# Attention score correction matmuls widened to all 128 partitions, with persistent zero-padded K-residual tiles and a resized stack tag

A Trainium2 kernel in Tile, reviewed for correctness before it was run.

## The reference

~~~python
import math
import jax, jax.numpy as jnp
from jax import lax
import numpy as np
D_MODEL = 1024
BATCH = 1
SEQ = 512
DEPTH = 2
DIFF_HEADS = 4
DIFF_HEAD_DIM = 64
DIFF_WIDTH = DIFF_HEADS * 2 * DIFF_HEAD_DIM
SB_HEADS = 8
SB_HEAD_DIM = 64
SB_WIDTH = SB_HEADS * SB_HEAD_DIM
IN_COLS = 3 * DIFF_WIDTH + 3 * SB_WIDTH + 2 * D_MODEL
FFN_HIDDEN = -(-(8 * D_MODEL) // (3 * 256)) * 256
Q_BLOCK = 128
ROPE_THETA = 10000.0
NORM_EPS = 1e-6
kernel_name = "hybrid_diffattn_stickbreaking_gated"
def rms_norm(x, g):
    xf = x.astype(jnp.float32)
    y = xf * lax.rsqrt(jnp.mean(xf * xf, axis=-1, keepdims=True) + NORM_EPS)
    return (y * g.astype(jnp.float32)).astype(x.dtype)
def rope_tables(seq, dim):
    pos = jnp.arange(seq, dtype=jnp.float32)
    inv = ROPE_THETA ** (-jnp.arange(0, dim, 2, dtype=jnp.float32) / dim)
    ang = pos[:, None] * inv[None, :]
    return jnp.cos(ang), jnp.sin(ang)
def apply_rope(t, cos, sin):
    c = cos[None, :, None, :].astype(t.dtype)
    s = sin[None, :, None, :].astype(t.dtype)
    t1, t2 = jnp.split(t, 2, axis=-1)
    return jnp.concatenate([t1 * c - t2 * s, t2 * c + t1 * s], axis=-1)
def to_blocks(t):
    b, h, s, d = t.shape
    return t.reshape(b, h, s // Q_BLOCK, Q_BLOCK, d).transpose(2, 0, 1, 3, 4)
def from_blocks(o):
    nb, b, h, q, dv = o.shape
    return o.transpose(1, 0, 3, 2, 4).reshape(b, nb * q, h, dv)
def diff_attention(q1, q2, k1, k2, v, lam):
    s_len = k1.shape[2]
    kpos = jnp.arange(s_len)
    qpos_blocks = kpos.reshape(-1, Q_BLOCK)
    scale = DIFF_HEAD_DIM ** -0.5
    def block(args):
        qb1, qb2, qpos = args
        mask = kpos[None, :] <= qpos[:, None]
        def probs(qb, k):
            sc = jnp.einsum('bhqd,bhkd->bhqk', qb, k).astype(jnp.float32) * scale
            sc = jnp.where(mask, sc, -jnp.inf)
            return jax.nn.softmax(sc, axis=-1)
        w = probs(qb1, k1) - lam * probs(qb2, k2)
        return jnp.einsum('bhqk,bhkd->bhqd', w.astype(v.dtype), v)
    o = lax.map(block, (to_blocks(q1), to_blocks(q2), qpos_blocks))
    return from_blocks(o)
def stick_breaking_attention(q, k, v):
    s_len = k.shape[2]
    kpos = jnp.arange(s_len)
    qpos_blocks = kpos.reshape(-1, Q_BLOCK)
    scale = SB_HEAD_DIM ** -0.5
    def block(args):
        qb, qpos = args
        mask = kpos[None, :] < qpos[:, None]
        z = jnp.einsum('bhqd,bhkd->bhqk', qb, k).astype(jnp.float32) * scale
        log_beta = jax.nn.log_sigmoid(z)
        log_rem = jnp.where(mask, jax.nn.log_sigmoid(-z), 0.0)
        key_axis = log_rem.ndim - 1
        after = lax.cumsum(log_rem, axis=key_axis, reverse=True) - log_rem
        a = jnp.where(mask, jnp.exp(log_beta + after), 0.0)
        return jnp.einsum('bhqk,bhkd->bhqd', a.astype(v.dtype), v)
    o = lax.map(block, (to_blocks(q), qpos_blocks))
    return from_blocks(o)
def hybrid_layer(x, cos, sin, layer, g_attn, w_in, b_gate, lam_p, subln, w_o_diff, w_o_sb,
                 w_out, g_ffn, w_ffn_in, w_ffn_out):
    b, s, _ = x.shape
    h = rms_norm(x, g_attn)
    proj = h @ w_in
    offs = np.cumsum([DIFF_WIDTH, DIFF_WIDTH, DIFF_WIDTH, SB_WIDTH, SB_WIDTH, SB_WIDTH]).tolist()
    dq, dk, dv, sq, sk, sv, gates = jnp.split(proj, offs, axis=-1)
    dq = apply_rope(dq.reshape(b, s, 2 * DIFF_HEADS, DIFF_HEAD_DIM), cos, sin)
    dk = apply_rope(dk.reshape(b, s, 2 * DIFF_HEADS, DIFF_HEAD_DIM), cos, sin)
    dq = dq.reshape(b, s, DIFF_HEADS, 2, DIFF_HEAD_DIM).transpose(3, 0, 2, 1, 4)
    dk = dk.reshape(b, s, DIFF_HEADS, 2, DIFF_HEAD_DIM).transpose(3, 0, 2, 1, 4)
    dv = dv.reshape(b, s, DIFF_HEADS, 2 * DIFF_HEAD_DIM).transpose(0, 2, 1, 3)
    lam_init = 0.8 - 0.6 * math.exp(-0.3 * layer)
    lp = lam_p.astype(jnp.float32)
    lam = jnp.exp(jnp.sum(lp[0] * lp[1])) - jnp.exp(jnp.sum(lp[2] * lp[3])) + lam_init
    o_diff = diff_attention(dq[0], dq[1], dk[0], dk[1], dv, lam)
    o_diff = (rms_norm(o_diff, subln) * (1.0 - lam_init)).reshape(b, s, DIFF_WIDTH)
    sq = sq.reshape(b, s, SB_HEADS, SB_HEAD_DIM).transpose(0, 2, 1, 3)
    sk = sk.reshape(b, s, SB_HEADS, SB_HEAD_DIM).transpose(0, 2, 1, 3)
    sv = sv.reshape(b, s, SB_HEADS, SB_HEAD_DIM).transpose(0, 2, 1, 3)
    o_sb = stick_breaking_attention(sq, sk, sv).reshape(b, s, SB_WIDTH)
    g_diff, g_sb = jnp.split(jax.nn.sigmoid(gates + b_gate), 2, axis=-1)
    merged = g_diff * (o_diff @ w_o_diff) + g_sb * (o_sb @ w_o_sb)
    x = x + merged @ w_out
    h2 = rms_norm(x, g_ffn)
    gate, up = jnp.split(h2 @ w_ffn_in, 2, axis=-1)
    return x + (jax.nn.silu(gate) * up) @ w_ffn_out
def setup_inputs(seed: int = 0) -> dict:
    key = jax.random.key(seed)
    ks = jax.random.split(key, 14)
    f32 = jnp.float32
    nrm = lambda k, shape, scale: jax.random.normal(k, shape, f32) * scale
    return {
        "x": nrm(ks[0], (BATCH, SEQ, D_MODEL), 1.0),
        "norm_attn": 1.0 + nrm(ks[1], (DEPTH, D_MODEL), 0.02),
        "w_in": nrm(ks[2], (DEPTH, D_MODEL, IN_COLS), D_MODEL ** -0.5),
        "b_gate": nrm(ks[3], (DEPTH, 2 * D_MODEL), 0.02),
        "diff_lambda": nrm(ks[4], (DEPTH, 4, DIFF_HEAD_DIM), 0.1),
        "diff_subln": 1.0 + nrm(ks[5], (DEPTH, 2 * DIFF_HEAD_DIM), 0.02),
        "w_o_diff": nrm(ks[6], (DEPTH, DIFF_WIDTH, D_MODEL), DIFF_WIDTH ** -0.5),
        "w_o_sb": nrm(ks[7], (DEPTH, SB_WIDTH, D_MODEL), SB_WIDTH ** -0.5),
        "w_out": nrm(ks[8], (DEPTH, D_MODEL, D_MODEL), D_MODEL ** -0.5),
        "norm_ffn": 1.0 + nrm(ks[9], (DEPTH, D_MODEL), 0.02),
        "w_ffn_in": nrm(ks[10], (DEPTH, D_MODEL, 2 * FFN_HIDDEN), D_MODEL ** -0.5),
        "w_ffn_out": nrm(ks[11], (DEPTH, FFN_HIDDEN, D_MODEL), FFN_HIDDEN ** -0.5),
        "norm_final": 1.0 + nrm(ks[12], (D_MODEL,), 0.02),
    }
def reference(x, norm_attn, w_in, b_gate, diff_lambda, diff_subln, w_o_diff, w_o_sb, w_out,
              norm_ffn, w_ffn_in, w_ffn_out, norm_final):
    cos, sin = rope_tables(x.shape[1], DIFF_HEAD_DIM)
    for layer in range(DEPTH):
        x = hybrid_layer(x, cos, sin, layer, norm_attn[layer], w_in[layer], b_gate[layer],
                         diff_lambda[layer], diff_subln[layer], w_o_diff[layer], w_o_sb[layer],
                         w_out[layer], norm_ffn[layer], w_ffn_in[layer], w_ffn_out[layer])
    return rms_norm(x, norm_final)
_drawn_inputs = setup_inputs
def setup_inputs(seed=0):
    import zlib
    import numpy as np
    out = dict(_drawn_inputs(seed))
    spreads = {}
    factors = {'b_gate': 8.0, 'diff_subln': 4.787, 'norm_ffn': 2.958, 'norm_final': 2.889}
    for name, (base, spread) in spreads.items():
        noise = np.random.default_rng([zlib.crc32(name.encode()), seed]).standard_normal(out[name].shape)
        drawn = base * np.exp(spread * noise) if base else spread * noise
        out[name] = __import__('jax').numpy.asarray(drawn.astype(out[name].dtype))
    for name, factor in factors.items():
        out[name] = (out[name] * factor).astype(out[name].dtype)
    return out
~~~

## The kernel before

This version passed the check below.

~~~python
import math
from contextlib import ExitStack
import concourse.bass as bass
from concourse import mybir
from concourse._compat import with_exitstack
from concourse.masks import make_identity
F32 = mybir.dt.float32
F32R = mybir.dt.float32r
BF16 = mybir.dt.bfloat16
AF = mybir.ActivationFunctionType
ALU = mybir.AluOpType
AX = mybir.AxisListType
P = 128
DEPTH = 2
S = 512
D = 1024
KT = D // P
HID = 2816
NH = HID // P
EPS = 1e-6
NEG = -1.0e30
SEG = {0: (0, 0, 0, 128), 2: (0, 128, 128, 384), 3: (1, 0, 512, 512), 1: (2, 0, 1024, 256)}
BANKS = ((0, 512), (512, 512), (1024, 256))
TSEG = {0: (0, 0, 0), 1: (1, 0, 512), 3: (1, 384, 896), 2: (2, 0, 1024)}
C_NA, C_NF, C_NL, C_BG, C_SL, C_LP = 0, 16, 32, 40, 72, 74
BUFS = dict(mx=4, sm=4, blk=12, tmp=5, stk=8, v=3, wk=4, wT=3)
BANK_BUFS = dict(mm=3, at=5)
W_BUFS, W_AHEAD = 4, 2
GATES_IN_BLK = 4
FILL = (3, 3, 3, 3, 4, 4, 4, 4)
LAG = 2
def f32(ap):
    return ap.bitcast(F32)
@with_exitstack
def trunk(ctx: ExitStack, tc, xT, par, tab, scn, msk, w_in, w_o, w_out, w_fi, w_fo, out):
    nc = tc.nc
    cst = ctx.enter_context(tc.tile_pool(name="cst", bufs=1))
    wp = ctx.enter_context(tc.tile_pool(name="wp", bufs=3))
    hp = ctx.enter_context(tc.tile_pool(name="hp", bufs=8))
    rp = ctx.enter_context(tc.tile_pool(name="rp", bufs=2))
    psm = ctx.enter_context(tc.tile_pool(name="psm", bufs=3, space=bass.MemoryType.PSUM))
    def bank(tag, name):
        return psm.tile([P, 512], F32, name=name, tag=tag, bufs=BANK_BUFS[tag])
    UNITS = [("s", i) for i in range(4)] + [("d", i) for i in range(4)]
    def unit_groups(u):
        kind, i = u
        return [("in", c + i) for c in ((4, 0, 8) if kind == "d" else (16, 12, 20))]
    GATES = []
    for m in range(8):
        GATES += [("in", 24 + 8 + m), ("in", 24 + m)]
    layer_order = list(unit_groups(UNITS[0]))
    slots = []
    gi = 0
    for n in range(8):
        g = unit_groups(UNITS[n + 1]) if n < 7 else []
        while len(g) < FILL[n] and gi < len(GATES):
            g.append(GATES[gi])
            gi += 1
        slots.append(g)
        layer_order += g
    TAIL0 = GATES[gi:]
    layer_order += TAIL0
    layer_order += [("o", m) for m in range(8)] + [("out", m) for m in range(8)]
    layer_order += [("fi", j) for j in range(2 * NH)]
    layer_order += [("fo", m, c) for m in range(8) for c in range(3)]
    stream = [(l,) + k for l in range(DEPTH) for k in layer_order]
    def w_src(k):
        l, kind, i = k[:3]
        if kind == "fo":
            c0, c1 = k[3] * 1024, min(k[3] * 1024 + 1024, HID)
            return w_fo[l, i][:, c0:c1]
        return {"in": w_in, "o": w_o, "out": w_out, "fi": w_fi}[kind][l, i]
    ready = []
    state = {"next": 0}
    def w_pieces(*steps):
        n = state["next"]
        state["next"] = n + 1
        src = w_src(stream[n])
        cols = src.shape[1]
        raw = wp.tile([P, 1024], F32, name=f"wr{n}", tag="wr", bufs=2)
        hi = wp.tile([P, 1024], F32R, name=f"wh{n}", tag="wh", bufs=W_BUFS)
        lo = wp.tile([P, 1024], F32R, name=f"wl{n}", tag="wl", bufs=W_BUFS)
        ready.append((stream[n], hi, lo))
        at = 0
        for n_cols in steps:
            c = slice(at, min(at + n_cols, cols))
            at = c.stop
            nc.sync.dma_start(out=raw[:, c], in_=src[:, c])
            nc.scalar.copy(out=hi[:, c], in_=raw[:, c])
            eng = nc.gpsimd if stream[n][1] == "in" and n % 4 == 0 else nc.vector
            eng.tensor_tensor(out=lo[:, c], in0=raw[:, c], in1=f32(hi[:, c]), op=ALU.subtract)
            yield
    def w_prefetch():
        for _ in w_pieces(1024):
            pass
    def w_get(*key):
        while len(ready) <= W_AHEAD and state["next"] < len(stream):
            w_prefetch()
        k, hi, lo = ready.pop(0)
        assert k == key, (k, key)
        return hi, lo
    pt = cst.tile([P, C_LP], F32, name="pt")
    nc.scalar.dma_start(out=pt, in_=par[:, :C_LP])
    ident = cst.tile([P, P], F32, name="ident")
    make_identity(nc, ident)
    ones_d = cst.tile([P, P], F32, name="ones_d")
    nc.vector.memset(ones_d, 1.0 / D)
    ones_v = cst.tile([P, P], F32R, name="ones_v")
    nc.vector.tensor_scalar(out=ones_v, in0=ones_d, scalar1=D / 128.0, scalar2=None, op0=ALU.mult)
    eps = cst.tile([P, 1], F32, name="eps")
    nc.vector.memset(eps, EPS)
    warm = bank("mm", "warm")
    for i in range(9):
        nc.tensor.matmul(warm[:, :P], ones_d, ones_d, start=True, stop=True)
    xs = []
    for k in range(KT):
        xs.append(cst.tile([P, S], F32, name=f"x{k}"))
    def rsqrt_of(make, ms, name):
        y, t = make(f"y{name}"), make(f"t{name}")
        nc.scalar.activation(out=y, in_=ms, func=AF.Ln, bias=eps[:, 0:1])
        state["exp"] = nc.scalar.activation(out=y, in_=y, func=AF.Exp, scale=-0.5)
        nc.vector.scalar_tensor_tensor(out=t, in0=y, scalar=-0.5, in1=y, op0=ALU.mult, op1=ALU.mult)
        nc.vector.scalar_tensor_tensor(out=t, in0=ms, scalar=EPS, in1=t, op0=ALU.add, op1=ALU.mult)
        nc.vector.scalar_tensor_tensor(out=y, in0=t, scalar=1.5, in1=y, op0=ALU.add, op1=ALU.mult)
        return y
    class Norm:
        def __init__(self, gcol, name, split=True):
            self.g, self.name, self.split = gcol, name, split
            self.h = []
            self.acc = rp.tile([P, S], F32, name=f"acc{name}", tag="acc", bufs=1)
        def feed(self, k, square=True):
            x = xs[k]
            if self.split:
                g = pt[:, self.g + k:self.g + k + 1]
                hi = hp.tile([P, S], F32R, name=f"hh{self.name}{k}", tag="hh")
                lo = hp.tile([P, S], F32R, name=f"hl{self.name}{k}", tag="hl")
                nc.scalar.activation(out=hi, in_=x, func=AF.Copy, scale=g)
                nc.vector.scalar_tensor_tensor(out=lo, in0=x, scalar=g, in1=f32(hi), op0=ALU.mult, op1=ALU.subtract)
                self.h.append((hi, lo))
            if square:
                self.square(k)
        def square(self, k):
            x = xs[k]
            if k == 0:
                nc.scalar.activation(out=self.acc, in_=x, func=AF.Square)
            else:
                sq = rp.tile([P, S], F32, name=f"sq{self.name}{k}", tag="sq", bufs=1)
                nc.scalar.activation(out=sq, in_=x, func=AF.Square)
                eng = nc.vector if k >= 6 else nc.gpsimd
                eng.tensor_tensor(out=self.acc, in0=self.acc, in1=sq, op=ALU.add)
        def finish(self):
            b = bank("at", f"ms{self.name}")
            nc.tensor.matmul(b, ones_d, self.acc, start=True, stop=True)
            return rsqrt_of(lambda n: rp.tile([P, S], F32, name=n, tag="r"), b, self.name)
    def mm(dst, key, rhs, first=True, last=True):
        hi, lo = w_get(*key)
        mm_tiles(dst, hi, lo, rhs, first, last)
    def mm_tiles(dst, hi, lo, rhs, first, last, c0=0):
        n = len(rhs)
        for k in range(n):
            rh, rl = rhs[k]
            c = slice((c0 + k) * P, (c0 + k + 1) * P)
            nc.tensor.matmul(dst, hi[:, c], rh, start=first and k == 0, stop=False)
            nc.tensor.matmul(dst, lo[:, c], rh, start=False, stop=False)
            nc.tensor.matmul(dst, hi[:, c], rl, start=False, stop=last and k == n - 1)
    def table(name, after=None):
        if after is None:
            return nc.scalar.preload_act_table_set(name)
        with tc.issue_after(after.ins):
            return nc.scalar.preload_act_table_set(name)
    LNEXP = "natural_log_exp_and_others"
    table(LNEXP)
    nrm = Norm(C_NA, "a0")
    pieces = [w_pieces(128, 384, 512), w_pieces(512, 512), w_pieces(1024)]
    for k in range(KT):
        for p in {0: (0,), 1: (0, 1), 2: (2,), 4: (0,), 5: (1,)}.get(k, ()):
            next(pieces[p])
        nc.sync.dma_start(out=xs[k], in_=xT[k])
        nrm.feed(k, square=False)
    for g in pieces:
        for _ in g:
            pass
    for k in range(KT):
        nrm.square(k)
    mk = cst.tile([P, 2, P], F32, name="mk")
    nc.sync.dma_start(out=mk, in_=msk)
    lam = cst.tile([P, DEPTH], F32, name="lam")
    gsub = cst.tile([P, DEPTH], F32, name="gsub")
    lctx = ExitStack()
    lcst = lctx.enter_context(tc.tile_pool(name="lcst", bufs=1))
    lpt = lcst.tile([P, DEPTH, 2, 2, 64], F32, name="lpt")
    nc.sync.dma_start(out=lpt.rearrange("p l a b d -> p (l a b d)"), in_=par[:, C_LP:])
    lpp = lcst.tile([P, DEPTH, 2, 64], F32, name="lpp")
    lps = lcst.tile([P, DEPTH, 2], F32, name="lps")
    for l in range(DEPTH):
        nc.vector.tensor_tensor(out=lpp[:, l], in0=lpt[:, l, :, 0], in1=lpt[:, l, :, 1], op=ALU.mult)
        nc.vector.tensor_reduce(out=lps[:, l], in_=lpp[:, l], axis=AX.X, op=ALU.add)
        nc.scalar.activation(out=lps[:, l], in_=lps[:, l], func=AF.Exp)
        li = 0.8 - 0.6 * math.exp(-0.3 * l)
        nc.vector.scalar_tensor_tensor(out=lam[:, l:l + 1], in0=lps[:, l, 1:2], scalar=-li,
                                       in1=lps[:, l, 0:1], op0=ALU.add, op1=ALU.subtract)
        nc.vector.tensor_scalar(out=gsub[:, l:l + 1], in0=pt[:, C_SL + l:C_SL + l + 1],
                                scalar1=1.0 - li, scalar2=None, op0=ALU.mult)
    msf = lcst.tile([P, 1280], F32, name="msf")
    nc.sync.dma_start(out=msf, in_=scn)
    msc = cst.tile([P, 1280], BF16, name="msc")
    nc.gpsimd.tensor_copy(out=msc, in_=msf)
    lctx.close()
    free_tags = ["mm", "mm", "at", "mm", "at", "at", "at", "at"]
    fcount = [0]
    def fbank(name):
        t = free_tags[fcount[0] % len(free_tags)]
        fcount[0] += 1
        return bank(t, name)
    for l in range(DEPTH):
        h = nrm.h
        with ExitStack() as ac:
            u0 = unit_groups(UNITS[0])
            b0 = [bank("at", f"p0{i}_{l}") for i in range(3)]
            w0 = [w_get(l, *key) for key in u0]
            for k in range(KT):
                for b, (hi, lo) in zip(b0, w0):
                    mm_tiles(b, hi, lo, h[k:k + 1], k == 0, k == KT - 1, k)
            r = nrm.finish()
            table("sigmoid_and_others", state["exp"])
            ap_ = ac.enter_context(tc.tile_pool(name=f"att{l}", bufs=1))
            def T(tag, name, shape=(P, S), dt=F32):
                return ap_.tile(list(shape), dt, name=f"{name}_{l}", tag=tag, bufs=BUFS.get(tag, 1))
            def blk(name, dt=F32):
                return T("blk", name, dt=dt)
            def tmp(name, dt=F32):
                return T("tmp", name, dt=dt)
            cs = T("cs", "cs", (P, 2, S))
            nc.sync.dma_start(out=cs, in_=tab)
            nc.vector.tensor_tensor(out=cs[:, 0], in0=cs[:, 0], in1=r, op=ALU.mult)
            nc.vector.tensor_tensor(out=cs[:, 1], in0=cs[:, 1], in1=r, op=ALU.mult)
            gates = {}
            pair = [None]
            TAIL = list(TAIL0)
            def gate_group(key):
                b = bank("mm", f"pg{key[1]}_{l}")
                mm(b, (l,) + key, h)
                j = key[1] - 24
                n = len(gates)
                if n < GATES_IN_BLK:
                    t = blk(f"gt{j}")
                elif n < GATES_IN_BLK + BUFS["stk"]:
                    t = T("stk", f"gt{j}")
                else:
                    q = (n - GATES_IN_BLK - BUFS["stk"]) % 2
                    if q == 0:
                        pair[0] = T("wk", f"gt{j}", (P, 1280))
                    t = pair[0][:, q * S:q * S + S]
                nc.vector.tensor_tensor(out=t, in0=b, in1=r, op=ALU.mult)
                gates[j] = t
            class Unit:
                def __init__(self, u):
                    self.kind, self.i = u
                    self.n = f"{self.kind}{self.i}"
                    self.done = 0
                def scaled(self, b, name):
                    t = tmp(name)
                    nc.vector.tensor_tensor(out=t, in0=b, in1=r, op=ALU.mult)
                    return t
                def rope(self, b, name):
                    u = tmp(name + "u")
                    t = tmp(name)
                    us = tmp(name + "s")
                    nc.scalar.copy(out=us, in_=b)
                    nc.gpsimd.tensor_tensor(out=u, in0=us, in1=cs[:, 1], op=ALU.mult)
                    nc.vector.tensor_tensor(out=t, in0=us, in1=cs[:, 0], op=ALU.mult)
                    for a in range(4):
                        o = a ^ 1
                        nc.sync.dma_start(out=us[o * 32:o * 32 + 32, :], in_=u[a * 32:a * 32 + 32, :])
                    nc.gpsimd.tensor_tensor(out=t, in0=t, in1=us, op=ALU.add)
                    return t
                def group(self, key, b=None):
                    which = self.done
                    self.done += 1
                    if b is None:
                        b = bank("mm", f"p{self.n}{which}_{l}")
                        mm(b, (l,) + key, h)
                    if which < 2:
                        t = (self.rope if self.kind == "d" else self.scaled)(b, f"{'kq'[which]}n{self.n}")
                        (self.stack_k if which == 0 else self.stack_q)(t)
                    else:
                        self.value(self.scaled(b, f"vn{self.n}"))
                def stk(self, name):
                    return T("stk", name + self.n, dt=F32R)
                def stack_k(self, t):
                    ka, kb, kl = self.stk("ka"), self.stk("kb"), self.stk("kl")
                    nc.scalar.copy(out=ka[0:64], in_=t[0:64])
                    nc.scalar.copy(out=kb[64:128], in_=t[64:128])
                    nc.vector.tensor_copy(out=ka[64:128], in_=t[0:64])
                    nc.vector.tensor_copy(out=kb[0:64], in_=t[64:128])
                    nc.vector.tensor_tensor(out=kl[0:64], in0=t[0:64], in1=f32(ka[0:64]), op=ALU.subtract)
                    nc.vector.tensor_tensor(out=kl[64:128], in0=t[64:128], in1=f32(kb[64:128]), op=ALU.subtract)
                    self.k = (ka, kb, kl)
                def stack_q(self, t):
                    qa, qb = self.stk("qa"), self.stk("qb")
                    nc.scalar.copy(out=qa[0:64], in_=t[0:64])
                    nc.scalar.copy(out=qb[64:128], in_=t[64:128])
                    nc.gpsimd.tensor_tensor(out=qa[64:128], in0=t[0:64], in1=f32(qa[0:64]), op=ALU.subtract)
                    nc.gpsimd.tensor_tensor(out=qb[0:64], in0=t[64:128], in1=f32(qb[64:128]), op=ALU.subtract)
                    self.q = (qa, qb)
                def value(self, t):
                    b = bank("at", f"vt{self.n}_{l}")
                    for i in range(4):
                        nc.tensor.transpose(b[:, i * P:(i + 1) * P], t[:, i * P:(i + 1) * P], ident)
                    v = T("v", f"v{self.n}", (P, 2, 4, P), F32R)
                    if self.kind == "d":
                        vb = v.rearrange("p a t d -> p a (t d)")
                        nc.scalar.copy(out=vb[:, 0], in_=b)
                        nc.vector.tensor_tensor(out=vb[:, 1], in0=b, in1=f32(vb[:, 0]), op=ALU.subtract)
                    else:
                        bv = b.rearrange("p (t c d) -> p t c d", t=4, c=2)
                        for c in range(2):
                            hs, ls = (slice(0, 64), slice(64, 128))[::1 - 2 * c]
                            nc.scalar.copy(out=v[:, c, :, hs], in_=bv[:, :, c])
                            nc.vector.tensor_tensor(out=v[:, c, :, ls], in0=bv[:, :, c], in1=f32(v[:, c, :, hs]),
                                                    op=ALU.subtract)
                    self.v = v
                def scores(self, c):
                    ka, kl = self.k[c], self.k[2]
                    qs = self.q[c]
                    hs = slice(c * 64, c * 64 + 64)
                    bs = [bank("at", f"s{self.n}{c}{i}_{l}") for i in range(3)]
                    for qb in (0, 2, 3, 1):
                        bi, c0, _, n = SEG[qb]
                        qc = slice(qb * P, qb * P + P)
                        dst = bs[bi][:, c0:c0 + n]
                        nc.tensor.matmul(dst, qs[:, qc], ka[:, 0:n], start=True, stop=False)
                        nc.tensor.matmul(dst, qs[hs, qc], kl[hs, 0:n], start=False, stop=True)
                    return bs
                def transposed(self, w, name):
                    bs = [bank("at", f"t{name}{i}_{l}") for i in range(3)]
                    hi = T("wT", "th" + name, (P, 1280), F32R)
                    lo = T("wT", "tl" + name, (P, 1280), F32R)
                    for i, kbs in enumerate(((0,), (1, 3), (2,))):
                        for kb in kbs:
                            _, c0, _ = TSEG[kb]
                            for qb in range(kb, 4):
                                _, _, s0, _ = SEG[qb]
                                nc.tensor.transpose(bs[i][:, c0 + (qb - kb) * P:c0 + (qb - kb + 1) * P],
                                                    w[:, s0 + kb * P:s0 + (kb + 1) * P], ident)
                        o, n = BANKS[i]
                        nc.scalar.copy(out=hi[:, o:o + n], in_=bs[i][:, :n])
                        nc.vector.tensor_tensor(out=lo[:, o:o + n], in0=bs[i][:, :n], in1=f32(hi[:, o:o + n]),
                                                op=ALU.subtract)
                    return hi, lo
            class SB(Unit):
                def maps(self, c):
                    name = f"{self.n}{c}"
                    bs = self.scores(c)
                    e = T("wk", "e" + name, (P, 1280))
                    z = T("wk", "z" + name, (P, 1280))
                    for i, (o, n) in enumerate(BANKS):
                        nc.scalar.activation(out=e[:, o:o + n], in_=bs[i][:, :n], func=AF.Sigmoid, scale=-0.125)
                    for i, (o, n) in enumerate(BANKS):
                        state["sig"] = nc.scalar.activation(out=z[:, o:o + n], in_=bs[i][:, :n], func=AF.Sigmoid,
                                                            scale=0.125)
                    for o in (0, 384, 896, 1152):
                        d = z[:, o:o + P]
                        nc.gpsimd.tensor_tensor(out=d, in0=d, in1=mk[:, 1], op=ALU.mult)
                    nc.vector.tensor_tensor_scan(out=e[:, ::-1], data0=e[:, ::-1], data1=msc[:, ::-1], initial=1.0,
                                                 op0=ALU.mult, op1=ALU.max)
                    nc.gpsimd.tensor_tensor(out=z[:, 0:1279], in0=z[:, 0:1279], in1=e[:, 1:1280], op=ALU.mult)
                    return z
                def mix(self, c, a):
                    name = f"{self.n}{c}"
                    hi, lo = self.transposed(a, name)
                    b = bank("at", f"av{name}_{l}")
                    for kb in range(4):
                        _, _, o = TSEG[kb]
                        n = S - kb * P
                        st = self.v[:, c, kb]
                        nc.tensor.matmul(b[:, kb * P:], st, hi[:, o:o + n], start=kb == 0, stop=False)
                        nc.tensor.matmul(b[:, kb * P:], st, lo[:, o:o + n], start=False, stop=kb == 3)
                    if c == 0:
                        self.o = blk("o" + self.n)
                    hs, ls = (slice(0, 64), slice(64, 128))[::1 - 2 * c]
                    nc.scalar.copy(out=self.o[hs], in_=b[ls])
                    nc.vector.tensor_tensor(out=self.o[hs], in0=b[hs], in1=self.o[hs], op=ALU.add)
                def first(self, c):
                    self.a = getattr(self, "a", {})
                    self.a[c] = self.maps(c)
                def second(self, c):
                    self.mix(c, self.a[c])
            class Diff(Unit):
                def maps(self, c):
                    name = f"{self.n}{c}"
                    bs = self.scores(c)
                    p = T("wk", "p" + name, (P, 1280))
                    mx = T("mx", "mx" + name, (P, 4))
                    sm = T("sm", "sm" + name, (P, 4))
                    for qb in (0, 2, 3, 1):
                        bi, c0, s0, n = SEG[qb]
                        d = bs[bi][:, c0 + n - P:c0 + n]
                        nc.vector.tensor_tensor(out=d, in0=d, in1=mk[:, 0], op=ALU.add)
                        nc.vector.tensor_reduce(out=mx[:, qb:qb + 1], in_=bs[bi][:, c0:c0 + n], axis=AX.X, op=ALU.max)
                    nc.vector.tensor_scalar(out=mx, in0=mx, scalar1=-0.125, scalar2=None, op0=ALU.mult)
                    for qb in (0, 2, 3, 1):
                        bi, c0, s0, n = SEG[qb]
                        with tc.issue_after(state["tab"].ins):
                            nc.scalar.activation(out=p[:, s0:s0 + n], in_=bs[bi][:, c0:c0 + n], func=AF.Exp,
                                                 scale=0.125, bias=mx[:, qb:qb + 1], accum_out=sm[:, qb:qb + 1])
                    nc.vector.reciprocal(out=sm, in_=sm)
                    if c == 1:
                        nc.vector.tensor_scalar(out=sm, in0=sm, scalar1=lam[:, l:l + 1], scalar2=None, op0=ALU.mult)
                    else:
                        for qb in (0, 2, 3, 1):
                            bi, c0, s0, n = SEG[qb]
                            nc.gpsimd.tensor_scalar(out=p[:, s0:s0 + n], in0=p[:, s0:s0 + n],
                                                    scalar1=sm[:, qb:qb + 1], scalar2=None, op0=ALU.mult)
                    return p, sm
                def mix(self, m1, m2):
                    (p1, _), (p2, s2) = m1, m2
                    for qb in (0, 2, 3, 1):
                        bi, c0, s0, n = SEG[qb]
                        nc.vector.scalar_tensor_tensor(out=p1[:, s0:s0 + n], in0=p2[:, s0:s0 + n],
                                                       scalar=s2[:, qb:qb + 1], in1=p1[:, s0:s0 + n],
                                                       op0=ALU.mult, op1=ALU.add)
                    hi, lo = self.transposed(p1, self.n)
                    b = bank("at", f"av{self.n}_{l}")
                    for kb in range(4):
                        _, _, o = TSEG[kb]
                        n = S - kb * P
                        vh, vl = self.v[:, 0, kb], self.v[:, 1, kb]
                        nc.tensor.matmul(b[:, kb * P:], vh, hi[:, o:o + n], start=kb == 0, stop=False)
                        nc.tensor.matmul(b[:, kb * P:], vh, lo[:, o:o + n], start=False, stop=False)
                        nc.tensor.matmul(b[:, kb * P:], vl, hi[:, o:o + n], start=False, stop=kb == 3)
                    self.o = blk("o" + self.n)
                    o = tmp("of" + self.n)
                    sq = tmp("os" + self.n)
                    nc.scalar.copy(out=o, in_=b)
                    nc.scalar.activation(out=sq, in_=b, func=AF.Square)
                    ms = bank("at", f"om{self.n}_{l}")
                    sqh = tmp("oh" + self.n, F32R)
                    sql = tmp("ol" + self.n, F32R)
                    nc.scalar.activation(out=sqh, in_=b, func=AF.Square)
                    nc.vector.tensor_tensor(out=sql, in0=sq, in1=f32(sqh), op=ALU.subtract)
                    nc.tensor.matmul(ms, ones_v, sqh, start=True, stop=False)
                    nc.tensor.matmul(ms, ones_v, sql, start=False, stop=True)
                    y = rsqrt_of(tmp, ms, f"o{self.n}")
                    nc.vector.scalar_tensor_tensor(out=self.o, in0=o, scalar=gsub[:, l:l + 1], in1=y,
                                                   op0=ALU.mult, op1=ALU.mult)
                def first(self, c):
                    self.m = getattr(self, "m", {})
                    self.m[c] = self.maps(c)
                def second(self, c):
                    if c == 1:
                        self.mix(self.m[0], self.m[1])
            units = [(SB if u[0] == "s" else Diff)(u) for u in UNITS]
            for key, b in zip(u0, b0):
                units[0].group(key, b)
            def fill(key):
                n = sum(u.done == 3 for u in units)
                if n < 8 and key in unit_groups(UNITS[n]):
                    units[n].group(key)
                else:
                    gate_group(key)
            for i in range(16 + LAG):
                g = []
                if i < 16:
                    g = slots[i // 2]
                    hf = (len(g) + 1) // 2
                    g = g[:hf] if i % 2 == 0 else g[hf:]
                if i < 16:
                    units[i // 2].first(i % 2)
                    if i == 7:
                        state["tab"] = table(LNEXP, state["sig"])
                else:
                    g = [TAIL.pop(0)] if TAIL else []
                for key in g[:1]:
                    fill(key)
                if i >= LAG:
                    units[(i - LAG) // 2].second((i - LAG) % 2)
                for key in g[1:]:
                    fill(key)
            for key in TAIL:
                fill(key)
            def parts(t, hi, lo):
                nc.scalar.copy(out=hi, in_=t)
                nc.vector.tensor_tensor(out=lo, in0=t, in1=f32(hi), op=ALU.subtract)
                return hi, lo
            os_, od_ = [], []
            for dst, us in ((os_, units[:4]), (od_, units[4:])):
                for u in us:
                    dst.append(parts(u.o, hp.tile([P, S], F32R, name=f"oh{u.n}_{l}", tag="hh"),
                                     hp.tile([P, S], F32R, name=f"ol{u.n}_{l}", tag="hl")))
            merged = []
            for m in range(8):
                hi, lo = w_get(l, "o", m)
                bs, bd = fbank(f"ws{m}_{l}"), fbank(f"wd{m}_{l}")
                mm_tiles(bs, hi, lo, os_, True, True, 4)
                mm_tiles(bd, hi, lo, od_, True, True, 0)
                gd, gs = gates[m], gates[8 + m]
                bg = C_BG + 16 * l
                with tc.issue_after(state["exp"].ins):
                    nc.scalar.activation(out=gs, in_=gs, func=AF.Sigmoid, bias=pt[:, bg + 8 + m:bg + 9 + m])
                    sig = nc.scalar.activation(out=gd, in_=gd, func=AF.Sigmoid, bias=pt[:, bg + m:bg + 1 + m])
                nc.vector.tensor_tensor(out=gs, in0=bs, in1=gs, op=ALU.mult)
                nc.vector.tensor_tensor(out=gd, in0=bd, in1=gd, op=ALU.mult)
                nc.vector.tensor_tensor(out=gd, in0=gd, in1=gs, op=ALU.add)
                if m < 3 or m - 3 < BUFS["wk"] - 2:
                    t = T("wT" if m < 3 else "wk", f"mt{m}", (P, 1280), F32R)
                    mh, ml = t[:, 0:S], t[:, S:2 * S]
                else:
                    mh, ml = blk(f"mh{m}", F32R), blk(f"ml{m}", F32R)
                merged.append(parts(gd, mh, ml))
            table(LNEXP, sig)
            nrm = Norm(C_NF + 8 * l, f"f{l}")
            for m in range(8):
                b = fbank(f"wo{m}_{l}")
                mm(b, (l, "out", m), merged)
                nc.vector.tensor_tensor(out=xs[m], in0=b, in1=xs[m], op=ALU.add)
                nrm.feed(m)
        h = nrm.h
        with ExitStack() as fc:
            fp = fc.enter_context(tc.tile_pool(name=f"ffn{l}", bufs=1))
            act = []
            for j in range(NH):
                bg = fbank(f"fg{j}_{l}")
                mm(bg, (l, "fi", 2 * j), h)
                bu = fbank(f"fu{j}_{l}")
                mm(bu, (l, "fi", 2 * j + 1), h)
                if j == 0:
                    r = nrm.finish()
                g = fp.tile([P, S], F32, name=f"g{j}_{l}", tag="g", bufs=3)
                u = fp.tile([P, S], F32, name=f"u{j}_{l}", tag="u", bufs=3)
                nc.vector.tensor_tensor(out=g, in0=bg, in1=r, op=ALU.mult)
                silu = nc.scalar.activation(out=g, in_=g, func=AF.Silu)
                nc.vector.tensor_tensor(out=u, in0=bu, in1=r, op=ALU.mult)
                nc.gpsimd.tensor_tensor(out=u, in0=u, in1=g, op=ALU.mult)
                hi = fp.tile([P, S], F32R, name=f"ah{j}_{l}", tag="a", bufs=2 * NH)
                lo = fp.tile([P, S], F32R, name=f"al{j}_{l}", tag="a", bufs=2 * NH)
                nc.scalar.copy(out=hi, in_=u)
                nc.vector.tensor_tensor(out=lo, in0=u, in1=f32(hi), op=ALU.subtract)
                act.append((hi, lo))
            table(LNEXP, silu)
            last = l == DEPTH - 1
            nrm = Norm(C_NL if last else C_NA + 8 * (l + 1), f"a{l + 1}", split=not last)
            for m in range(7 if last else 8):
                b = fbank(f"fo{m}_{l}")
                for c in range(3):
                    mm(b, (l, "fo", m, c), act[8 * c:8 * c + 8], c == 0, c == 2)
                nc.vector.tensor_tensor(out=xs[m], in0=b, in1=xs[m], op=ALU.add)
                nrm.feed(m)
                if last:
                    nc.scalar.activation(out=xs[m], in_=xs[m], func=AF.Copy, scale=pt[:, C_NL + m:C_NL + m + 1])
            if last:
                w7 = [w_get(l, "fo", 7, c) for c in range(3)]
                H = S // 2
                for t in range(2):
                    ts = slice(t * H, t * H + H)
                    b = fbank(f"fo7{t}")
                    for c, (hi, lo) in enumerate(w7):
                        a = [(u[:, ts], v[:, ts]) for u, v in act[8 * c:8 * c + 8]]
                        mm_tiles(b[:, :H], hi, lo, a, c == 0, c == 2)
                    x7 = xs[7][:, ts]
                    nc.vector.tensor_tensor(out=x7, in0=b[:, :H], in1=x7, op=ALU.add)
                    sq = fp.tile([P, H], F32, name=f"sq7{t}", tag="g", bufs=3)
                    nc.scalar.activation(out=sq, in_=x7, func=AF.Square)
                    ms = bank("at", f"ms7{t}")
                    nc.tensor.matmul(ms[:, :H], ones_d, nrm.acc[:, ts], start=True, stop=False)
                    nc.tensor.matmul(ms[:, :H], ones_d, sq, start=False, stop=True)
                    nc.scalar.activation(out=x7, in_=x7, func=AF.Copy, scale=pt[:, C_NL + 7:C_NL + 8])
                    r = rsqrt_of(lambda n: rp.tile([P, H], F32, name=n, tag="r"), ms[:, :H], f"z{t}")
                    for m in range(8):
                        eng = nc.gpsimd if m in (0, 2, 4) else nc.vector
                        eng.tensor_tensor(out=xs[m][:, ts], in0=xs[m][:, ts], in1=r, op=ALU.mult)
                        (nc.scalar if m % 2 else nc.sync).dma_start(out=out[m][:, ts], in_=xs[m][:, ts])
def _tiles(np, w, kt, nt):
    L = w.shape[0]
    return np.ascontiguousarray(w.reshape(L, kt, P, nt, P).transpose(0, 3, 2, 1, 4)).reshape(L, nt, P, kt * P)
def _constants(np):
    pos = np.arange(S, dtype=np.float32)
    inv = np.float32(10000.0) ** (-np.arange(0, 64, 2, dtype=np.float32) / np.float32(64))
    ang = pos[None, :] * inv.astype(np.float32)[:, None]
    cos, sin = np.cos(ang), np.sin(ang)
    tab = np.stack([np.concatenate([cos] * 4), np.concatenate([sin, -sin] * 2)], axis=1).astype(np.float32)
    q, k = np.arange(P)[:, None], np.arange(P)[None, :]
    msk = np.stack([np.where(k <= q, 0.0, NEG), np.where(k < q, 1.0, 0.0)], axis=1).astype(np.float32)
    scn = np.zeros((P, 1280), np.float32)
    for o in (0, 384, 896, 1152):
        scn[:, o:o + P] = 1.0 - msk[:, 1]
    return np.ascontiguousarray(tab), scn, np.ascontiguousarray(msk)
def kernel(**inputs):
    import numpy as np
    import concourse.bacc as _bacc
    import concourse.tile as _tile
    from concourse.bass_utils import run_bass_kernel_spmd as _run
    a = {k: np.asarray(v) for k, v in inputs.items()}
    tab, scn, msk = _constants(np)
    cols = lambda v: v.reshape(-1, P).T
    lp = np.broadcast_to(a["diff_lambda"].reshape(1, -1), (P, DEPTH * 256))
    par = np.concatenate([cols(a["norm_attn"]), cols(a["norm_ffn"]), cols(a["norm_final"]), cols(a["b_gate"]),
                          cols(a["diff_subln"]), lp], axis=1)
    w_o = np.concatenate([a["w_o_diff"], a["w_o_sb"]], axis=1)
    arrays = {
        "xT": np.ascontiguousarray(a["x"][0].T).reshape(KT, P, S),
        "par": np.ascontiguousarray(par), "tab": tab, "scn": scn, "msk": msk,
        "w_in": _tiles(np, a["w_in"], KT, 40), "w_o": _tiles(np, w_o, KT, 8),
        "w_out": _tiles(np, a["w_out"], KT, 8),
        "w_fi": np.ascontiguousarray(
            _tiles(np, a["w_ffn_in"], KT, 2 * NH).reshape(DEPTH, 2, NH, P, D).transpose(0, 2, 1, 3, 4)
        ).reshape(DEPTH, 2 * NH, P, D),
        "w_fo": _tiles(np, a["w_ffn_out"], NH, 8),
    }
    nc = _bacc.Bacc("TRN2", target_bir_lowering=False, num_devices=1)
    args = [nc.dram_tensor(f"in_{k}_dram", v.shape, mybir.dt.from_np(v.dtype), kind="ExternalInput").ap()
            for k, v in arrays.items()]
    args.append(nc.dram_tensor("out_0_dram", (KT, P, S), F32, kind="ExternalOutput").ap())
    with _tile.TileContext(nc, schedule_with_timeline_sim=True) as tc:
        trunk(tc, *args)
    r = _run(nc, [{f"in_{k}_dram": v for k, v in arrays.items()}], core_ids=[0])
    o = r.results[0]["out_0_dram"].reshape(D, S)
    return np.ascontiguousarray(o.T).reshape(1, S, D)
~~~

## The change

The low-order key correction in `scores` used only the 64 partitions of one head. The change gives each head its own residual tile whose other half is zero, so both score matmuls of a block use the same full stationary operand `qs[:, qc]`. Two pairs of residual tiles alternate between units and are zeroed once per layer. The `stk` tag shrinks from 8 slots to 6 to pay for them, and two gate tiles later reuse the first residual pair.

~~~diff
--- before.py
+++ after.py
@@ -22,9 +22,9 @@
 SEG = {0: (0, 0, 0, 128), 2: (0, 128, 128, 384), 3: (1, 0, 512, 512), 1: (2, 0, 1024, 256)}
 BANKS = ((0, 512), (512, 512), (1024, 256))
 TSEG = {0: (0, 0, 0), 1: (1, 0, 512), 3: (1, 384, 896), 2: (2, 0, 1024)}
 C_NA, C_NF, C_NL, C_BG, C_SL, C_LP = 0, 16, 32, 40, 72, 74
-BUFS = dict(mx=4, sm=4, blk=12, tmp=5, stk=8, v=3, wk=4, wT=3)
+BUFS = dict(mx=4, sm=4, blk=12, tmp=5, stk=6, v=3, wk=4, wT=3)
 BANK_BUFS = dict(mm=3, at=5)
 W_BUFS, W_AHEAD = 4, 2
 GATES_IN_BLK = 4
 FILL = (3, 3, 3, 3, 4, 4, 4, 4)
@@ -233,8 +233,12 @@
             cs = T("cs", "cs", (P, 2, S))
             nc.sync.dma_start(out=cs, in_=tab)
             nc.vector.tensor_tensor(out=cs[:, 0], in0=cs[:, 0], in1=r, op=ALU.mult)
             nc.vector.tensor_tensor(out=cs[:, 1], in0=cs[:, 1], in1=r, op=ALU.mult)
+            klz = [[T(f"klz{b}{c}", f"klz{b}{c}", dt=F32R) for c in range(2)] for b in range(2)]
+            for b in range(2):
+                for c in range(2):
+                    nc.gpsimd.memset(f32(klz[b][c])[64 - 64 * c:128 - 64 * c], 0.0)
             gates = {}
             pair = [None]
             TAIL = list(TAIL0)
             def gate_group(key):
@@ -245,8 +249,10 @@
                 if n < GATES_IN_BLK:
                     t = blk(f"gt{j}")
                 elif n < GATES_IN_BLK + BUFS["stk"]:
                     t = T("stk", f"gt{j}")
+                elif n < GATES_IN_BLK + BUFS["stk"] + 2:
+                    t = T(f"klz0{n - GATES_IN_BLK - BUFS['stk']}", f"gt{j}")
                 else:
                     q = (n - GATES_IN_BLK - BUFS["stk"]) % 2
                     if q == 0:
                         pair[0] = T("wk", f"gt{j}", (P, 1280))
@@ -287,15 +293,16 @@
                         self.value(self.scaled(b, f"vn{self.n}"))
                 def stk(self, name):
                     return T("stk", name + self.n, dt=F32R)
                 def stack_k(self, t):
-                    ka, kb, kl = self.stk("ka"), self.stk("kb"), self.stk("kl")
+                    ka, kb = self.stk("ka"), self.stk("kb")
+                    kl = klz[UNITS.index((self.kind, self.i)) % 2]
                     nc.scalar.copy(out=ka[0:64], in_=t[0:64])
                     nc.scalar.copy(out=kb[64:128], in_=t[64:128])
                     nc.vector.tensor_copy(out=ka[64:128], in_=t[0:64])
                     nc.vector.tensor_copy(out=kb[0:64], in_=t[64:128])
-                    nc.vector.tensor_tensor(out=kl[0:64], in0=t[0:64], in1=f32(ka[0:64]), op=ALU.subtract)
-                    nc.vector.tensor_tensor(out=kl[64:128], in0=t[64:128], in1=f32(kb[64:128]), op=ALU.subtract)
+                    nc.vector.tensor_tensor(out=kl[0][0:64], in0=t[0:64], in1=f32(ka[0:64]), op=ALU.subtract)
+                    nc.vector.tensor_tensor(out=kl[1][64:128], in0=t[64:128], in1=f32(kb[64:128]), op=ALU.subtract)
                     self.k = (ka, kb, kl)
                 def stack_q(self, t):
                     qa, qb = self.stk("qa"), self.stk("qb")
                     nc.scalar.copy(out=qa[0:64], in_=t[0:64])
@@ -320,18 +327,17 @@
                             nc.vector.tensor_tensor(out=v[:, c, :, ls], in0=bv[:, :, c], in1=f32(v[:, c, :, hs]),
                                                     op=ALU.subtract)
                     self.v = v
                 def scores(self, c):
-                    ka, kl = self.k[c], self.k[2]
+                    ka, kl = self.k[c], self.k[2][c]
                     qs = self.q[c]
-                    hs = slice(c * 64, c * 64 + 64)
                     bs = [bank("at", f"s{self.n}{c}{i}_{l}") for i in range(3)]
                     for qb in (0, 2, 3, 1):
                         bi, c0, _, n = SEG[qb]
                         qc = slice(qb * P, qb * P + P)
                         dst = bs[bi][:, c0:c0 + n]
                         nc.tensor.matmul(dst, qs[:, qc], ka[:, 0:n], start=True, stop=False)
-                        nc.tensor.matmul(dst, qs[hs, qc], kl[hs, 0:n], start=False, stop=True)
+                        nc.tensor.matmul(dst, qs[:, qc], kl[:, 0:n], start=False, stop=True)
                     return bs
                 def transposed(self, w, name):
                     bs = [bank("at", f"t{name}{i}_{l}") for i in range(3)]
                     hi = T("wT", "th" + name, (P, 1280), F32R)
~~~

## The check

The check is the build for the chip, then a run in the instruction-level simulator with its race detector on. The run must end, and the outputs must be finite and agree with the reference within bounds. The ways it can end:

A. it passes
B. a data race: two accesses to the same memory (SBUF, PSUM or DRAM) that nothing orders, a PSUM bank conflict among them
C. a semaphore race: a wait that different increments can meet, or an increment or clear that is not ordered with a wait and can change what the wait sees
D. deadlock or hang: instructions wait on each other for ever, whether the build finds the cycle, the simulator stops, or the run times out
E. NaN or inf turns up in an output or on the way
F. wrong values: finite, but they differ from the reference by more than the check allows
G. a read of memory that was never written or still holds another tile's data, or an access out of bounds
H. the build refuses the kernel: no space, an operand or instruction that the hardware rules do not allow, or a check of the builder such as low-precision accumulation
I. the chip stops the program with an error

## The review, before the run

**Algebra.** For c=0, `qa` holds q_hi in rows 0–63 and q_lo in rows 64–127. `kl[0]` holds k_lo in rows 0–63 and zeros above. The product is q_hi·k_lo + q_lo·0, the old term. For c=1 the halves swap: the memset covers `[0:64]` and `kl[1][64:128]` is written. Values are unchanged, and every row of `kl[:, 0:n]` is written.

**Residual reuse.** Units alternate through `UNITS.index(...) % 2`. Unit n+2 overwrites its half during the slot of unit n+1, after both `scores` calls of unit n in program order. Tile therefore sees an ordinary WAR. The zero half is never rewritten while the tile serves as a residual. GpSimd and VectorE write disjoint partitions, and PE waits on both.

**`stk` with 6 slots.** A unit now takes four tiles.
- When `qa'`, `qb'` of unit n+1 are requested, `scores(0)` of unit n is already behind, so `ka`, `qa` are free.
- The live tiles are `kb`, `qb`, `ka'`, `kb'`. Four plus two makes six, which fits.
- `scores(1)` then frees two more before `ka''`, `kb''`.

Program order is always feasible, so no slot cycle appears.

**Gates.** Gates 0–3 use `blk`, 4–9 `stk`, 10–11 `klz00`/`klz01`, and 12–15 two `wk` pairs. `FILL` places seven gates in the slots, and i=16 and 17 place gates 7 and 8. Gates 10 and 11 therefore come after the loop. The last residual reader of pair 0 is unit 6, at i=12 and 13, so its single slot can be released. For n=12, `q` is 0, so `pair[0]` is renewed correctly.

**SBUF space.** Per partition:
- `cst` about 21,920 B, `wp` 40,960, `hp` 32,768, `rp` 8,192.
- The attention pool was 103,680 and is now 107,776.

The total is about 211,616 B. The Trainium skill's SBUF page gives about 208 KiB usable (212,992 B). That leaves roughly 1.3 KiB, tight but fitting. The FFN pool needs 102,400 B and is unaffected.

**PSUM.** There are still 3 + 5 banks. Each destination still gets `start=True`, then an accumulating matmul, on the same region. No new bank user appears.

**Python scope.** The new `b` and `c` loop variables are reassigned before any later use. `klz` is captured per layer.

**VectorE.** The changed subtracts keep both inputs on the same start partition.

**Least trusted place: the zero fill.** `nc.gpsimd.memset(f32(klz[b][c])[64 - 64 * c:128 - 64 * c], 0.0)` writes float32 through a bitcast into a tile declared `F32R`. The matmul `nc.tensor.matmul(dst, qs[:, qc], kl[:, 0:n], ...)` then reads those bytes as float32r.

Every other float32r operand in the kernel comes from an instruction whose output operand is itself `F32R`:
- `nc.scalar.copy(out=hi[:, c], ...)`, Norm's `nc.scalar.activation(out=hi, ...)` and the `lo` subtracts;
- the stacks, `v`, `sqh` and `sql`;
- `ones_v`, a plain constant that is produced by a `tensor_scalar` from `ones_d` rather than by a memset.

Elsewhere `f32()` appears only on inputs. This memset is the first float32 write to feed a float32r matmul. Zero is exact in either format, so the simulator's values would be right. A build rule that judges producers by output dtype cannot see that, and would reject the operand as not rounded to float32r. The detour for `ones_v` suggests such a rule. A safe form would zero the half with an `F32R`-output instruction, such as a VectorE copy or multiply from a float32 zero source.

No line in the kernel shows that a bitcast memset is accepted, so this suspicion stays open. The other suspicions close.

Chances: A 0.42, B 0.01, C 0.01, D 0.02, E 0.01, F 0.02, G 0.01, H 0.49, I 0.01.

Forecast: H

## The result

The version passed the check. It also gave the right result on a Trainium2 chip.

## An earlier try

An earlier version of this change was refused by the build:

~~~text
ValueError: Not enough space for pool "att0" with 101.25 kb per partition, max_allocated=0 in MemoryType.SB. There was 98.4375 kb per partition left
  Pool allocated at kernel.py:231
  line 620, in kernel: trunk(tc, *args)
~~~

From that version to this one:

~~~diff
--- before.py
+++ after.py
@@ -23,7 +23,7 @@
 BANKS = ((0, 512), (512, 512), (1024, 256))
 TSEG = {0: (0, 0, 0), 1: (1, 0, 512), 3: (1, 384, 896), 2: (2, 0, 1024)}
 C_NA, C_NF, C_NL, C_BG, C_SL, C_LP = 0, 16, 32, 40, 72, 74
-BUFS = dict(mx=4, sm=4, blk=12, tmp=5, stk=8, v=3, wk=4, wT=3)
+BUFS = dict(mx=4, sm=4, blk=12, tmp=5, stk=6, v=3, wk=4, wT=3)
 BANK_BUFS = dict(mm=3, at=5)
 W_BUFS, W_AHEAD = 4, 2
 GATES_IN_BLK = 4
@@ -112,11 +112,6 @@
     warm = bank("mm", "warm")
     for i in range(9):
         nc.tensor.matmul(warm[:, :P], ones_d, ones_d, start=True, stop=True)
-    klz = [[cst.tile([P, S], F32R, name=f"klz{b}{c}") for c in range(2)] for b in range(2)]
-    for b in range(2):
-        for c in range(2):
-            z = slice(64 - 64 * c, 128 - 64 * c)
-            nc.gpsimd.memset(f32(klz[b][c])[z], 0.0)
     xs = []
     for k in range(KT):
         xs.append(cst.tile([P, S], F32, name=f"x{k}"))
@@ -239,6 +234,10 @@
             nc.sync.dma_start(out=cs, in_=tab)
             nc.vector.tensor_tensor(out=cs[:, 0], in0=cs[:, 0], in1=r, op=ALU.mult)
             nc.vector.tensor_tensor(out=cs[:, 1], in0=cs[:, 1], in1=r, op=ALU.mult)
+            klz = [[T(f"klz{b}{c}", f"klz{b}{c}", dt=F32R) for c in range(2)] for b in range(2)]
+            for b in range(2):
+                for c in range(2):
+                    nc.gpsimd.memset(f32(klz[b][c])[64 - 64 * c:128 - 64 * c], 0.0)
             gates = {}
             pair = [None]
             TAIL = list(TAIL0)
@@ -251,6 +250,8 @@
                     t = blk(f"gt{j}")
                 elif n < GATES_IN_BLK + BUFS["stk"]:
                     t = T("stk", f"gt{j}")
+                elif n < GATES_IN_BLK + BUFS["stk"] + 2:
+                    t = T(f"klz0{n - GATES_IN_BLK - BUFS['stk']}", f"gt{j}")
                 else:
                     q = (n - GATES_IN_BLK - BUFS["stk"]) % 2
                     if q == 0:
~~~

## Which parts matter

Each of these was run through the same check:

- the change without its part at lines 26 to 26 (from `BUFS = dict(mx=4, sm=4, blk=12, tmp=5, stk=8, v=3, wk=4, wT=3)`) of the kernel before: was refused by the build ("ValueError: Not enough space for pool "att0" with 109.25 kb per partition, max_allocated=0 in MemoryType.SB. There was 106.4375 kb per partition left /   Pool allocated at kernel.py:226 /   line 621, in kernel: trunk(tc, *args)")

## Why

**Space.** This was the tightest margin, and the runs decide it.
- The earlier try put the four `klz` tiles in `cst`. The 98.4375 kb left could not hold a 101.25 kb `att0`.
- With `klz` inside the attention pool but `stk=8`, the pool needed 109.25 kb against 106.4375 kb.
- Two fewer `stk` slots of 2 KiB each bring the need to 105.25 kb, which leaves about 1.19 kb.

Placement matters too. The `ffn` pool takes 6 + 6 + 88 = 100 KiB. If `klz` had stayed in `cst`, that would exceed the 98.4375 kb left even with `stk=6` (arithmetic, not run).

**Six `stk` slots.** The k and q groups of unit n+1 are filled at i=2n, after `scores(0)` of unit n and before its `scores(1)`.
- Once `ka` and `qa` are read, the live tiles are `kb`, `qb`, `ka'`, `kb'`, `qa'`, `qb'`, which is exactly six.
- The old code had the same peak plus two `kl` tiles, which made eight. The cut matches the tiles that moved out.
- Later, gates 4 to 9 fill all six slots. Gate 4 stands at i=14, after `scores(0)` of unit 7 and before its `scores(1)`, when only `kb` and `qb` of that unit are still to be read. Gates 5 to 9 stand after `scores(1)`.

One slot fewer would make `qb'` wait for `scores(1)`, which stands later in the code. Whether that still schedules was not run.

**Two residual pairs.** `kl = klz[UNITS.index((self.kind, self.i)) % 2]` puts the next writer of a pair at i=2n+2. Both `scores` calls of unit n stand at i=2n and i=2n+1. With a single pair, the residual of unit n+1 would be written before `scores(1)` of unit n in code order. The second head would then use the wrong correction (not run).

**Zero half.** The matmul `nc.tensor.matmul(dst, qs[:, qc], kl[:, 0:n], start=False, stop=True)` reads all 128 rows, so `qs`'s low-order rows must meet zeros.
- The memset slice is `[64:128]` for c=0 and `[0:64]` for c=1. `stack_k` writes the complements.
- Tile orders both writers before the PE read.
- Without the memset, the simulator's NaN fill or an earlier tile's bytes would be read (not run).
- The fill stands inside the layer loop. This matters because gates overwrite `klz00` and `klz01` in full during layer 0, and layer 1 opens a new pool.

**Gates in `klz00` and `klz01`.** `FILL` places seven gates in the slots, and i=16 and i=17 place one each. Gates 10 and 11 therefore follow the loop. The last reader of pair 0 is unit 6, at i=12 and i=13. The tag has one slot, so its release depends on those reads, which stand earlier.

Without that branch, gates 10 to 15 would need three `wk` pairs while the merge asks for two more of the four `wk` slots. Whether that would schedule was not run.

**PSUM.** `start=True` is still on the first matmul of each block and the second accumulates into the same `dst`. The flags and `dst` are unchanged; the second matmul now contracts over 128 rows in place of 64 and reads a per-head residual tile.

**float32 write into an `F32R` tile.** `nc.gpsimd.memset(f32(klz[b][c])[...], 0.0)` was accepted, and the results agreed. Zero needs no rounding.

**Not settled.** Only the `BUFS` line was left out in a run. The claims on pair alternation, zero fill and gate placement rest on reading the code. Whether the build has any dtype rule for producers of float32r operands is not shown, only that this form gets through.

## On a chip

The result reports a correct run on a Trainium2 chip, so correctness there does not hang on the simulator alone. Nothing shown gives timing, so whether the full-height second matmul or the smaller `stk` tag changes speed stays open.

## The review in hindsight

The review forecast H at 0.49 and the version passed. The deciding step was: "A build rule that judges producers by output dtype cannot see that, and would reject the operand as not rounded to float32r. The detour for `ones_v` suggests such a rule." The rule was inferred from coding habit. No line, page statement or tool message cited there states it.

The code could not prove acceptance before a run. It did show that `f32` is only `ap.bitcast(F32)` and that the constant is an exact zero. One unsupported rule should not have outweighed a trace in which everything else closed.

The rest held up. The attention pool figure of 107,776 B is exactly 105.25 KiB, which agrees with the tool's 109.25 kb less two slots. The estimated slack of 1.3 KiB compares with about 1.19 kb by the tool's figures. The counts of live `stk` tiles, gate positions and the last reader of pair 0 agree with the code.

## What to carry to other kernels

When tiles move from a shared tag to tiles of their own, add up the bytes per partition for every pool that is open at the same time. Here the same four tiles were refused in the outer pool, refused in the inner pool with the old slot count, and accepted with two slots fewer. Recount the live tiles at the peak when the slot count drops. A suspected build rule that no page or message states is worth trying in a small build; here the code's habits seemed to hint at one, and the build accepted the form.
